# A change to a kernel

A Trainium2 kernel in Tile. Each change is traced through the code before it is run; then its result is given, and at the end why.

## The reference

~~~python
import jax, jax.numpy as jnp
from jax import lax
import numpy as np
D_MODEL = 1024
BATCH = 1
SEQ = 512
DEPTH = 1
DEC_BATCH = 1
DEC_SEQ = 64
PAST_LEN = 512
CHUNK = 64
D_A = D_MODEL
D_B = D_MODEL
CONV_A_WIDTH = 3
CONV_B_WIDTH = 31
D_FF = 2816
D_IN = 3 * D_A + 2 * D_B + 2 * D_MODEL
EPS = 1e-6
kernel_name = "hybrid_streaming_conv_encoder_step"
def rms_norm(x, g):
    xf = x.astype(jnp.float32)
    y = xf * lax.rsqrt(jnp.mean(xf * xf, axis=-1, keepdims=True) + EPS)
    return (y * g.astype(jnp.float32)).astype(x.dtype)
def layer_norm(x, g, b):
    xf = x.astype(jnp.float32)
    mu = jnp.mean(xf, axis=-1, keepdims=True)
    var = jnp.mean(jnp.square(xf - mu), axis=-1, keepdims=True)
    y = (xf - mu) * lax.rsqrt(var + EPS)
    return (y * g.astype(jnp.float32) + b.astype(jnp.float32)).astype(x.dtype)
def swiglu_ffn(x, w_gate_up, w_down):
    gate, up = jnp.split(x @ w_gate_up, 2, axis=-1)
    return (jax.nn.silu(gate) * up) @ w_down
def causal_depthwise_conv(x, hist, w):
    width = w.shape[0]
    xp = jnp.concatenate([hist.astype(x.dtype), x], axis=1)
    y = lax.conv_general_dilated(
        xp, w[:, None, :].astype(x.dtype), window_strides=(1,), padding="VALID",
        dimension_numbers=("NWC", "WIO", "NWC"), feature_group_count=x.shape[-1])
    new_hist = xp[:, xp.shape[1] - (width - 1):]
    return y, new_hist
def encoder_layer(x, hist_a, hist_b, ffn1_norm, ffn1_w_gate_up, ffn1_w_down, mix_norm, w_in,
                  conv_a_w, conv_b_w, conv_b_bias, conv_b_ln_g, conv_b_ln_b,
                  w_a_out, w_b_out, w_out, ffn2_norm, ffn2_w_gate_up, ffn2_w_down):
    x = x + 0.5 * swiglu_ffn(rms_norm(x, ffn1_norm), ffn1_w_gate_up, ffn1_w_down)
    h = rms_norm(x, mix_norm)
    p = h @ w_in
    cuts = [D_A, 2 * D_A, 3 * D_A, 3 * D_A + 2 * D_B, 3 * D_A + 2 * D_B + D_MODEL]
    a_b, a_c, a_v, b_u, gate_a, gate_b = jnp.split(p, cuts, axis=-1)
    a_conv, new_a = causal_depthwise_conv(a_c * a_v, hist_a, conv_a_w)
    y_a = (a_b * a_conv) @ w_a_out
    glu = b_u[..., :D_B] * jax.nn.sigmoid(b_u[..., D_B:])
    b_conv, new_b = causal_depthwise_conv(glu, hist_b, conv_b_w)
    b_act = jax.nn.silu(layer_norm(b_conv + conv_b_bias, conv_b_ln_g, conv_b_ln_b))
    y_b = b_act @ w_b_out
    merged = jax.nn.sigmoid(gate_a) * y_a + jax.nn.sigmoid(gate_b) * y_b
    x = x + merged @ w_out
    x = x + 0.5 * swiglu_ffn(rms_norm(x, ffn2_norm), ffn2_w_gate_up, ffn2_w_down)
    return x, new_a, new_b
def setup_inputs(seed: int = 0) -> dict:
    key = jax.random.key(seed)
    k = jax.random.split(key, 24)
    f32 = jnp.float32
    def nrm(kk, shape, scale):
        return jax.random.normal(kk, shape, f32) * scale
    def gain(kk, shape):
        return 1.0 + 0.02 * jax.random.normal(kk, shape, f32)
    L = DEPTH
    return {
        "x_prompt": nrm(k[0], (BATCH, SEQ, D_MODEL), 1.0),
        "x_sample": nrm(k[1], (DEC_BATCH, DEC_SEQ, D_MODEL), 1.0),
        "cache_conv_a": nrm(k[2], (L, DEC_BATCH, CONV_A_WIDTH - 1, D_A), 1.0),
        "cache_conv_b": nrm(k[3], (L, DEC_BATCH, CONV_B_WIDTH - 1, D_B), 1.0),
        "ffn1_norm": gain(k[4], (L, D_MODEL)),
        "ffn1_w_gate_up": nrm(k[5], (L, D_MODEL, 2 * D_FF), D_MODEL ** -0.5),
        "ffn1_w_down": nrm(k[6], (L, D_FF, D_MODEL), D_FF ** -0.5),
        "mix_norm": gain(k[7], (L, D_MODEL)),
        "w_in": nrm(k[8], (L, D_MODEL, D_IN), D_MODEL ** -0.5),
        "conv_a_w": nrm(k[9], (L, CONV_A_WIDTH, D_A), CONV_A_WIDTH ** -0.5),
        "conv_b_w": nrm(k[10], (L, CONV_B_WIDTH, D_B), CONV_B_WIDTH ** -0.5),
        "conv_b_bias": nrm(k[11], (L, D_B), 0.02),
        "conv_b_ln_g": gain(k[12], (L, D_B)),
        "conv_b_ln_b": nrm(k[13], (L, D_B), 0.02),
        "w_a_out": nrm(k[14], (L, D_A, D_MODEL), D_A ** -0.5),
        "w_b_out": nrm(k[15], (L, D_B, D_MODEL), D_B ** -0.5),
        "w_out": nrm(k[16], (L, D_MODEL, D_MODEL), D_MODEL ** -0.5),
        "ffn2_norm": gain(k[17], (L, D_MODEL)),
        "ffn2_w_gate_up": nrm(k[18], (L, D_MODEL, 2 * D_FF), D_MODEL ** -0.5),
        "ffn2_w_down": nrm(k[19], (L, D_FF, D_MODEL), D_FF ** -0.5),
        "final_norm": gain(k[20], (D_MODEL,)),
    }
def reference(x_prompt, x_sample, cache_conv_a, cache_conv_b, ffn1_norm, ffn1_w_gate_up,
              ffn1_w_down, mix_norm, w_in, conv_a_w, conv_b_w, conv_b_bias, conv_b_ln_g,
              conv_b_ln_b, w_a_out, w_b_out, w_out, ffn2_norm, ffn2_w_gate_up, ffn2_w_down,
              final_norm):
    xp, xs = x_prompt, x_sample
    pa, pb, sa, sb = [], [], [], []
    for l in range(DEPTH):
        w = (ffn1_norm[l], ffn1_w_gate_up[l], ffn1_w_down[l], mix_norm[l], w_in[l],
             conv_a_w[l], conv_b_w[l], conv_b_bias[l], conv_b_ln_g[l], conv_b_ln_b[l],
             w_a_out[l], w_b_out[l], w_out[l], ffn2_norm[l], ffn2_w_gate_up[l], ffn2_w_down[l])
        zero_a = jnp.zeros((xp.shape[0], CONV_A_WIDTH - 1, D_A), xp.dtype)
        zero_b = jnp.zeros((xp.shape[0], CONV_B_WIDTH - 1, D_B), xp.dtype)
        xp, hpa, hpb = encoder_layer(xp, zero_a, zero_b, *w)
        xs, hsa, hsb = encoder_layer(xs, cache_conv_a[l], cache_conv_b[l], *w)
        pa.append(hpa); pb.append(hpb); sa.append(hsa); sb.append(hsb)
    y_prompt = rms_norm(xp, final_norm)
    y_sample = rms_norm(xs, final_norm)
    new_conv_a_prompt = jnp.stack(pa, axis=0)
    new_conv_b_prompt = jnp.stack(pb, axis=0)
    new_conv_a_sample = jnp.stack(sa, axis=0)
    new_conv_b_sample = jnp.stack(sb, axis=0)
    return (y_prompt, y_sample, new_conv_a_prompt, new_conv_b_prompt, new_conv_a_sample, new_conv_b_sample)
_drawn_inputs = setup_inputs
def setup_inputs(seed=0):
    import zlib
    import numpy as np
    out = dict(_drawn_inputs(seed))
    spreads = {}
    factors = {'ffn1_norm': 4.79,
     'conv_b_bias': 5.01,
     'conv_b_ln_g': 46.387,
     'conv_b_ln_b': 45.075,
     'ffn2_norm': 8.0,
     'final_norm': 8.704,
     'cache_conv_a': 5.662}
    for name, (base, spread) in spreads.items():
        noise = np.random.default_rng([zlib.crc32(name.encode()), seed]).standard_normal(out[name].shape)
        drawn = base * np.exp(spread * noise) if base else spread * noise
        out[name] = __import__('jax').numpy.asarray(drawn.astype(out[name].dtype))
    for name, factor in factors.items():
        out[name] = (out[name] * factor).astype(out[name].dtype)
    return out
~~~

## The kernel

This version passes the check below.

~~~python
from contextlib import ExitStack, contextmanager
import concourse.bass as bass
import concourse.tile as tile
from concourse import mybir
from concourse._compat import with_exitstack
F32 = mybir.dt.float32
F32R = mybir.dt.float32r
I32 = mybir.dt.int32
AF = mybir.ActivationFunctionType
ALU = mybir.AluOpType
P = 128
D = 1024
KT = D // P
DFF = 2816
FT = DFF // P
SEQ = 512
DSEQ = 64
T = SEQ + DSEQ
H = T // 2
EPS = 1e-6
WA, WB = 3, 31
HA, HB = WA - 1, WB - 1
LA = HA + SEQ + HA + DSEQ
LB = HB + SEQ + HB + DSEQ
R_N1, R_NM, R_N2, R_NF = 0, 1, 2, 3
R_CA = 4
R_CB = R_CA + WA
R_BIAS = R_CB + WB
R_LG, R_LB = R_BIAS + 1, R_BIAS + 2
R_HA = R_LB + 1
R_HB = R_HA + HA
NPAR = R_HB + HB
NHIST = 2 * HB + 2 * HA
GROUPS = (range(0, FT // 2), range(FT // 2, FT))
LATE = range(5, KT)
FIRST_KS = (1, 3, 4)
FIRST_AT = (1, 3)
WARM = 10
@with_exitstack
def tile_encoder_step(
    ctx: ExitStack,
    tc: tile.TileContext,
    x, params, ffn1_gu, ffn1_dn, w_in, w_a_out, w_b_out, w_out, ffn2_gu, ffn2_dn,
    y, hist,
):
    nc = tc.nc
    cpool = ctx.enter_context(tc.tile_pool(name="cpool", bufs=1))
    wraw = ctx.enter_context(tc.tile_pool(name="wraw", bufs=3))
    wsp = ctx.enter_context(tc.tile_pool(name="wsp", bufs=3))
    act = ctx.enter_context(tc.tile_pool(name="act", bufs=42))
    conv = ctx.enter_context(tc.tile_pool(name="conv", bufs=KT))
    tmp = ctx.enter_context(tc.tile_pool(name="tmp", bufs=4))
    rpool = ctx.enter_context(tc.tile_pool(name="rpool", bufs=1))
    mmps = ctx.enter_context(tc.tile_pool(name="mmps", bufs=3, space=bass.MemoryType.PSUM))
    auxps = ctx.enter_context(tc.tile_pool(name="auxps", bufs=2, space=bass.MemoryType.PSUM))
    uid = [0]
    def nm(s):
        uid[0] += 1
        return f"{s}_{uid[0]}"
    def atile(dt=F32, n=T):
        return act.tile([P, LB], dt, tag="act", name=nm("act"))[:, :n]
    def ctile():
        return conv.tile([P, T], F32, tag="c", name=nm("c"))
    def ttile():
        return tmp.tile([P, T], F32, tag="tmp", name=nm("tmp"))
    def psum2():
        return mmps.tile([P, 2, 512], F32, tag="mm", name=nm("mm"))
    def halves(ap):
        return ap.rearrange("p (s n) -> p s n", s=2)
    def half(ap, s):
        return ap[:, s * H : (s + 1) * H]
    @contextmanager
    def background():
        at = tc.cur_priority
        tc.cur_priority = at + 1_000_000
        yield
        tc.cur_priority = at
    ones = cpool.tile([P, P], F32, tag="ones", name="ones")
    nc.gpsimd.memset(ones, 1.0)
    ones_r = cpool.tile([P, P], F32R, tag="ones_r", name="ones_r")
    eps = cpool.tile([P, 1], F32, tag="eps", name="eps")
    nc.gpsimd.memset(eps, EPS)
    prm_src = params.rearrange("p (r j) -> p r j", j=KT)
    gains = cpool.tile([P, R_CA, KT], F32, tag="gains", name="gains")
    nc.scalar.dma_start(gains, prm_src[:, :R_CA, :])
    prm = cpool.tile([P, NPAR - R_CA, KT], F32, tag="prm", name="prm")
    hst = cpool.tile([P, KT, NHIST], F32, tag="hst", name="hst")
    X = [cpool.tile([P, T], F32, tag=f"x{j}", name=f"x{j}") for j in range(KT)]
    def table(func):
        t = cpool.tile([P, 1], F32, tag="table", name=nm("table"))
        nc.scalar.activation(t, eps, func)
    table(AF.Silu)
    nc.scalar.copy(ones_r, ones)
    warm = auxps.tile([P, 512], F32, tag="aux", name="warm")
    for _ in range(WARM):
        nc.tensor.matmul(warm[:, :P], ones, ones, start=True, stop=True)
    def par(j, r, n=1):
        return gains[:, r : r + n, j] if r < R_CA else prm[:, r - R_CA : r - R_CA + n, j]
    class Stream:
        def __init__(self, ahead):
            self.src, self.ready, self.ahead, self.done = [], {}, ahead, 0
        def add(self, w, row0, k, col0, eng="dve", kept=False):
            ap = w[0, row0 : row0 + k * P, col0 : col0 + P].rearrange("(k p) n -> p k n", p=P)
            self.src.append((ap, k, eng, kept))
            return len(self.src) - 1
        def prep(self):
            n = self.done
            self.done += 1
            ap, k, eng, kept = self.src[n]
            raw = wraw.tile([P, KT, P], F32, tag="raw", name=nm("raw"))[:, :k, :]
            nc.sync.dma_start(raw, ap)
            if kept:
                hi, lo = (atile(F32R, k * P).rearrange("p (k n) -> p k n", n=P) for _ in range(2))
            else:
                hi, lo = (
                    wsp.tile([P, KT, P], F32R, tag=t, name=nm(t))[:, :k, :] for t in ("whi", "wlo")
                )
            nc.scalar.copy(hi, raw)
            e = nc.gpsimd if eng == "pool" else nc.vector
            e.tensor_tensor(lo, raw, hi.bitcast(F32), op=ALU.subtract)
            self.ready[n] = (hi, lo)
        def get(self, n):
            while self.done < min(len(self.src), n + 1 + self.ahead):
                self.prep()
            return self.ready.pop(n)
    ws = Stream(2)
    plan = {}
    def plan_tile(name, w, row0, ks, col0, **how):
        plan[name] = []
        for k in ks:
            plan[name].append(ws.add(w, row0, k, col0, **how))
            row0 += k * P
    FIRST = [("f1", "g", 0), ("f1", "u", 0), ("f1", "g", 1)]
    def gu_col(part, i):
        return i * P + (DFF if part == "u" else 0)
    def plan_ffn(f, gu, dn):
        for g, grp in enumerate(GROUPS):
            for i in grp:
                for part in "gu":
                    if (f, part, i) not in plan:
                        plan_tile((f, part, i), gu, 0, (KT,), gu_col(part, i))
            for j in range(KT):
                kept = f == "f2" and g == 1 and j in LATE
                plan_tile(
                    (f, "d", g, j), dn, grp[0] * P, (4, 4, 3) if kept else (6, 5), j * P, kept=kept
                )
    for name in FIRST:
        plan[name] = []
    row = 0
    for k in FIRST_KS:
        for name in FIRST:
            plan[name].append(ws.add(ffn1_gu, row, k, gu_col(*name[1:]), kept=True))
        row += k * P
    plan_ffn("f1", ffn1_gu, ffn1_dn)
    for j in range(KT):
        for b in (4, 3):
            plan_tile(("p", b, j), w_in, 0, (KT,), b * D + j * P)
    for j in range(KT):
        for b in (1, 2, 0):
            plan_tile(("p", b, j), w_in, 0, (KT,), b * D + j * P, eng="pool")
    for j in range(KT):
        plan_tile(("p", 5, j), w_in, 0, (KT,), 5 * D + j * P, eng="pool")
        plan_tile(("ya", j), w_a_out, 0, (KT,), j * P, eng="pool")
    for j in range(KT):
        plan_tile(("p", 6, j), w_in, 0, (KT,), 6 * D + j * P, eng="pool")
    for j in range(KT):
        plan_tile(("yb", j), w_b_out, 0, (KT,), j * P)
    for j in range(KT):
        plan_tile(("o", j), w_out, 0, (KT,), j * P)
    plan_ffn("f2", ffn2_gu, ffn2_dn)
    def mm(ps, w, kk, xs, first, last, parts=(0, 1)):
        (whi, wlo), (xh, xl) = w, xs
        for n, (a, b) in enumerate(((whi, xh), (whi, xl), (wlo, xh))):
            for s in parts:
                nc.tensor.matmul(
                    ps[:, s, :H], a[:, kk, :], half(b, s),
                    start=first and n == 0, stop=last and n == 2,
                )
    def chunks(name):
        got = []
        for n in plan[name]:
            w = ws.get(n)
            got += [(w, kk) for kk in range(ws.src[n][1])]
        return got
    early = {}
    def product(name, xs):
        if name in early:
            return early.pop(name)[:, :, :H]
        ps = psum2()
        k = 0
        for n in plan[name]:
            w = ws.get(n)
            for kk in range(ws.src[n][1]):
                mm(ps, w, kk, xs[k], k == 0, k == len(xs) - 1)
                k += 1
        return ps[:, :, :H]
    def split(v):
        hi, lo = atile(F32R), atile(F32R)
        nc.scalar.copy(hi, v)
        nc.vector.tensor_tensor(lo, v, hi.bitcast(F32), op=ALU.subtract)
        return hi, lo
    def split_scaled(v, g):
        hi, lo = atile(F32R), atile(F32R)
        nc.scalar.activation(hi, v, AF.Copy, scale=g)
        nc.vector.scalar_tensor_tensor(lo, v, g, hi.bitcast(F32), op0=ALU.mult, op1=ALU.subtract)
        return hi, lo
    class Sum:
        def __init__(self):
            self.acc = rpool.tile([P, T], F32, tag="acc", name=nm("acc"), bufs=2)
            self.n, self.last = 0, None
        def out(self):
            self.n += 1
            if self.n == 1:
                return self.acc
            self.last = ttile()
            return self.last
        def add(self, e):
            if 1 < self.n < KT:
                e.tensor_tensor(self.acc, self.acc, self.last, op=ALU.add)
        def square(self, v, adds, by=None):
            if by is nc.gpsimd:
                by.tensor_tensor(self.out(), v, v, op=ALU.mult)
            else:
                nc.scalar.activation(self.out(), v, AF.Square)
            self.add(adds)
        def plain(self, v):
            self.n += 1
            if self.n == 1:
                nc.gpsimd.tensor_copy(self.acc, v)
            elif self.n < KT:
                nc.gpsimd.tensor_tensor(self.acc, self.acc, v, op=ALU.add)
            else:
                self.last = v
        def total(self, s):
            p = auxps.tile([P, 512], F32, tag="aux", name=nm("aux"))[:, :H]
            nc.tensor.matmul(p, ones, half(self.acc, s), start=True, stop=False)
            nc.tensor.matmul(p, ones, half(self.last, s), start=False, stop=True)
            return p
    def rsqrt(out, a, scr):
        nc.vector.tensor_scalar(
            out.bitcast(I32), a.bitcast(I32), -0.5, 1597463007.0, op0=ALU.mult, op1=ALU.add
        )
        for _ in range(3):
            nc.vector.scalar_tensor_tensor(scr, out, -0.5, out, op0=ALU.mult, op1=ALU.mult)
            nc.vector.tensor_tensor(scr, scr, a, op=ALU.mult)
            nc.vector.scalar_tensor_tensor(out, scr, 1.5, out, op0=ALU.add, op1=ALU.mult)
    def rstd(total, parts=(0, 1)):
        a = ttile()
        r = rpool.tile([P, T], F32, tag="r", name=nm("r"), bufs=2)
        for s in parts:
            nc.vector.tensor_scalar(
                half(a, s), total.total(s), 1.0 / D, EPS, op0=ALU.mult, op1=ALU.add
            )
        span = slice(parts[0] * H, (parts[-1] + 1) * H)
        rsqrt(r[:, span], a[:, span], ttile()[:, span])
        return r
    ss = Sum()
    xg = []
    for j in range(KT):
        nc.sync.dma_start(X[j], x[j * P : (j + 1) * P, :])
        if j == 0:
            for _ in FIRST:
                ws.prep()
        xg.append(split_scaled(X[j], par(j, R_N1)))
        if j in FIRST_AT:
            for _ in FIRST:
                ws.prep()
    nc.sync.dma_start(prm, prm_src[:, R_CA:, :])
    for j in range(KT):
        ss.square(X[j], nc.vector, nc.scalar if j % 2 else nc.gpsimd)
    first = {name: psum2() for name in FIRST}
    firstw = {}
    for name in FIRST:
        firstw[name] = []
        for n in plan[name]:
            w = ws.ready.pop(n)
            firstw[name] += [(w, kk) for kk in range(ws.src[n][1])]
    for k in range(KT):
        if k == 5:
            R1 = rstd(ss)
        for name in FIRST:
            w, kk = firstw[name][k]
            mm(first[name], w, kk, xg[k], k == 0, k == KT - 1)
    early.update(first)
    def update(j, ps):
        nc.vector.scalar_tensor_tensor(halves(X[j]), ps, 0.5, halves(X[j]), op0=ALU.mult, op1=ALU.add)
    def ffn(f, xg, sums, finish, R=None):
        for g, grp in enumerate(GROUPS):
            hs = []
            for i in grp:
                t = ttile()
                ps = product((f, "g", i), xg)
                if R is None:
                    R = rstd(sums)
                nc.vector.tensor_tensor(halves(t), ps, halves(R), op=ALU.mult)
                nc.scalar.activation(t, t, AF.Silu)
                nc.gpsimd.tensor_tensor(t, t, R, op=ALU.mult)
                ps = product((f, "u", i), xg)
                nc.vector.tensor_tensor(halves(t), ps, halves(t), op=ALU.mult)
                hs.append(split(t))
            if g == 0:
                for j in range(KT):
                    update(j, product((f, "d", g, j), hs))
            else:
                finish(hs)
    def finish1(hs):
        for j in range(KT):
            update(j, product(("f1", "d", 1, j), hs))
            nxg.append(split_scaled(X[j], par(j, R_NM)))
            nss.square(X[j], nc.gpsimd)
    nss, nxg = Sum(), []
    ffn("f1", xg, ss, finish1, R1)
    ss, xg = nss, nxg
    def gated(name, xs, t, dst, h):
        ps = product(name, xs)
        for d0, s, n0, n in ((h, 0, 0, H), (h + H, 1, 0, SEQ - H), (2 * h + SEQ, 1, SEQ - H, DSEQ)):
            nc.vector.tensor_tensor(
                dst[:, d0 : d0 + n], ps[:, s, n0 : n0 + n], t[:, s * H + n0 : s * H + n0 + n],
                op=ALU.mult,
            )
    def history(dst, h, j, r_h, col):
        nc.gpsimd.memset(dst[:, :h], 0.0)
        nc.gpsimd.tensor_copy(dst[:, h + SEQ : 2 * h + SEQ], par(j, r_h, h))
    def keep_history(src, h, length, j, col):
        nc.gpsimd.tensor_copy(hst[:, j, col : col + h], src[:, SEQ : SEQ + h])
        nc.gpsimd.tensor_copy(hst[:, j, col + h : col + 2 * h], src[:, length - h : length])
    lnsum = Sum()
    R = None
    C = []
    for j in range(KT):
        t = ttile()
        ps = product(("p", 4, j), xg)
        if R is None:
            R = rstd(ss)
        nc.vector.tensor_tensor(halves(t), ps, halves(R), op=ALU.mult)
        nc.scalar.activation(t, t, AF.Sigmoid)
        nc.gpsimd.tensor_tensor(t, t, R, op=ALU.mult)
        G = atile(F32, LB)
        history(G, HB, j, R_HB, 0)
        gated(("p", 3, j), xg, t, G, HB)
        keep_history(G, HB, LB, j, 0)
        with background():
            N = LB - HB
            w = [
                conv.tile([P, LB], F32, tag="w", name=nm("w"), bufs=2)[:, :N] for _ in range(2)
            ]
            for k in range(WB):
                wk, gk, tap = w[k % 2], G[:, k : k + N], par(j, R_CB + k)
                if k == 0:
                    nc.vector.tensor_scalar(wk, gk, tap, par(j, R_BIAS), op0=ALU.mult, op1=ALU.add)
                elif k == 1:
                    nc.vector.tensor_scalar(wk, gk, tap, None, op0=ALU.mult)
                else:
                    nc.vector.scalar_tensor_tensor(wk, gk, tap, wk, op0=ALU.mult, op1=ALU.add)
            c = ctile()
            for o, i, n in ((0, 0, SEQ), (SEQ, HB + SEQ, DSEQ)):
                nc.vector.tensor_tensor(
                    c[:, o : o + n], w[0][:, i : i + n], w[1][:, i : i + n], op=ALU.add
                )
            lnsum.plain(c)
        C.append(c)
    AB = []
    R2 = rpool.tile([P, T], F32, tag="r2", name="r2")
    nc.gpsimd.tensor_tensor(R2, R, R, op=ALU.mult)
    for j in range(KT):
        t = ttile()
        ps = product(("p", 1, j), xg)
        nc.vector.tensor_tensor(halves(t), ps, halves(R2), op=ALU.mult)
        G = atile(F32, LA)
        history(G, HA, j, R_HA, 2 * HB)
        gated(("p", 2, j), xg, t, G, HA)
        keep_history(G, HA, LA, j, 2 * HB)
        N = LA - HA
        w = atile(F32, N)
        nc.scalar.activation(w, G[:, 0:N], AF.Copy, scale=par(j, R_CA))
        for k in range(1, WA):
            nc.vector.scalar_tensor_tensor(
                w, G[:, k : k + N], par(j, R_CA + k), w, op0=ALU.mult, op1=ALU.add
            )
        ps = product(("p", 0, j), xg)
        a = ttile()
        nc.vector.tensor_tensor(halves(a), ps, halves(R), op=ALU.mult)
        for o, i, n in ((0, 0, SEQ), (SEQ, HA + SEQ, DSEQ)):
            nc.vector.tensor_tensor(a[:, o : o + n], a[:, o : o + n], w[:, i : i + n], op=ALU.mult)
        AB.append(split(a))
    nc.scalar.dma_start(hist.rearrange("(j p) n -> p j n", p=P), hst)
    M, SGB, BA = [], [], []
    def center():
        mu = ttile()
        for s in range(2):
            nc.scalar.mul(half(mu, s), lnsum.total(s), 1.0 / D)
        var = Sum()
        for j in range(KT):
            nc.vector.tensor_tensor(C[j], C[j], mu, op=ALU.subtract)
            var.square(C[j], nc.vector if j % 2 else nc.gpsimd)
        return var
    def swish(j, RL):
        nc.vector.tensor_tensor(C[j], C[j], RL, op=ALU.mult)
        t = ttile()
        nc.scalar.activation(t, C[j], AF.Sigmoid, scale=par(j, R_LG), bias=par(j, R_LB))
        nc.vector.tensor_scalar(C[j], C[j], par(j, R_LG), par(j, R_LB), op0=ALU.mult, op1=ALU.add)
        nc.vector.tensor_tensor(t, t, C[j], op=ALU.mult)
        BA.append(split(t))
    for j in range(KT):
        if j == KT - 3:
            var = center()
        t = ttile()
        ps = product(("p", 5, j), xg)
        nc.vector.tensor_tensor(halves(t), ps, halves(R), op=ALU.mult)
        nc.scalar.activation(t, t, AF.Sigmoid)
        ps = product(("ya", j), AB)
        m = atile()
        nc.vector.tensor_tensor(halves(m), ps, halves(t), op=ALU.mult)
        M.append(m)
    RL = rstd(var)
    for j in range(KT):
        sg = atile()
        ps = product(("p", 6, j), xg)
        nc.vector.tensor_tensor(halves(sg), ps, halves(R), op=ALU.mult)
        nc.scalar.activation(sg, sg, AF.Sigmoid)
        SGB.append(sg)
        if 2 <= j < 7:
            swish(j - 2, RL)
    for j in range(5, KT):
        swish(j, RL)
    MS = []
    for j in range(KT):
        ps = product(("yb", j), BA)
        nc.vector.tensor_tensor(halves(SGB[j]), ps, halves(SGB[j]), op=ALU.mult)
        nc.vector.tensor_tensor(M[j], M[j], SGB[j], op=ALU.add)
        MS.append(split(M[j]))
    ss = Sum()
    xg = []
    for j in range(KT):
        ps = product(("o", j), MS)
        nc.vector.tensor_tensor(halves(X[j]), ps, halves(X[j]), op=ALU.add)
        xg.append(split_scaled(X[j], par(j, R_N2)))
        ss.square(X[j], nc.gpsimd)
    def finish2(hs):
        fsum = Sum()
        for j in range(LATE[0]):
            update(j, product(("f2", "d", 1, j), hs))
            fsum.square(X[j], nc.gpsimd)
        late = {}
        ydst = y.rearrange("(q a p) t -> q p a t", a=2, p=P)
        for s in range(2):
            fsum.n = LATE[0]
            for j in LATE:
                if s == 0:
                    late[j] = chunks(("f2", "d", 1, j))
                ps = psum2()
                for k, (w, kk) in enumerate(late[j]):
                    mm(ps, w, kk, hs[k], k == 0, k == len(hs) - 1, parts=(s,))
                xj = half(X[j], s)
                nc.vector.scalar_tensor_tensor(xj, ps[:, s, :H], 0.5, xj, op0=ALU.mult, op1=ALU.add)
                sq = half(fsum.out(), s)
                nc.scalar.activation(sq, xj, AF.Square)
                if j < KT - 1:
                    nc.gpsimd.tensor_tensor(half(fsum.acc, s), half(fsum.acc, s), sq, op=ALU.add)
            ys = []
            for q in range(KT // 2):
                yt = atile()
                for a in range(2):
                    nc.scalar.activation(
                        half(yt, a), half(X[2 * q + a], s), AF.Copy, scale=par(2 * q + a, R_NF)
                    )
                ys.append(yt)
            RF = half(rstd(fsum, (s,)), s)
            for q, yt in enumerate(ys):
                e = nc.gpsimd if q == 1 else nc.vector
                for a in range(2):
                    e.tensor_tensor(half(yt, a), half(yt, a), RF, op=ALU.mult)
                d = nc.scalar if q % 2 else nc.sync
                d.dma_start(ydst[q, :, :, s * H : (s + 1) * H], halves(yt))
    ffn("f2", xg, ss, finish2)
_WEIGHTS = [
    'ffn1_w_gate_up', 'ffn1_w_down', 'w_in', 'w_a_out', 'w_b_out', 'w_out', 'ffn2_w_gate_up',
    'ffn2_w_down',
]
def kernel(**inputs):
    import numpy as _np
    import concourse.bacc as _bacc
    import concourse.tile as _tile
    from concourse import mybir as _mybir
    from concourse.bass_utils import run_bass_kernel_spmd as _run
    def rows(name):
        return _np.asarray(inputs[name]).reshape(-1, D)
    x = _np.ascontiguousarray(_np.concatenate([rows('x_prompt'), rows('x_sample')]).T)
    params = _np.concatenate([rows(n) for n in (
        'ffn1_norm', 'mix_norm', 'ffn2_norm', 'final_norm', 'conv_a_w', 'conv_b_w', 'conv_b_bias',
        'conv_b_ln_g', 'conv_b_ln_b', 'cache_conv_a', 'cache_conv_b')])
    params = _np.ascontiguousarray(
        params.reshape(NPAR, KT, P).transpose(2, 0, 1)).reshape(P, NPAR * KT)
    nc = _bacc.Bacc("TRN2", target_bir_lowering=False, num_devices=1)
    arrays, args = {}, []
    given = {'x': x, 'params': params}
    given.update((n, _np.ascontiguousarray(inputs[n])) for n in _WEIGHTS)
    for name, a in given.items():
        arrays[f"in_{name}_dram"] = a
        args.append(nc.dram_tensor(f"in_{name}_dram", a.shape, _mybir.dt.from_np(a.dtype), kind="ExternalInput").ap())
    for name, shape in (("y", (D, T)), ("hist", (D, NHIST))):
        args.append(nc.dram_tensor(f"out_{name}_dram", shape, F32, kind="ExternalOutput").ap())
    with _tile.TileContext(nc) as tc:
        tile_encoder_step(tc, *args)
    r = _run(nc, [arrays], core_ids=[0]).results[0]
    y = _np.ascontiguousarray(r["out_y_dram"].T)
    hist = _np.ascontiguousarray(r["out_hist_dram"].T)[None, None]
    b, a = 2 * HB, 2 * HB + HA
    return (
        y[None, :SEQ], y[None, SEQ:],
        hist[:, :, b:a], hist[:, :, :HB], hist[:, :, a:], hist[:, :, HB:b],
    )
~~~

## The check

Each version is built for the chip and then run in the instruction-level simulator with its race detector on. The run must end, and the outputs must be finite and agree with the reference within bounds. A version can fail by a data race, a semaphore race, a deadlock, NaN or inf, wrong values, a read of memory that it has not written, or a refusal by the build. The simulator fills memory that was never written with NaN and refuses most reads of bytes that still belong to an earlier tile. Tile gives a tile its slot at its first write; tiles of one tag take their slots in the order in which the code first writes them, while other ready work may be reordered; a deadlock over slots is found when the kernel is built.

## Change 1, to the kernel above

~~~diff
--- before.py
+++ after.py
@@ -36,6 +36,7 @@
 FIRST_KS = (1, 3, 4)
 FIRST_AT = (1, 3)
 WARM = 10
+POOL_TAPS = 11
 @with_exitstack
 def tile_encoder_step(
     ctx: ExitStack,
@@ -47,7 +48,7 @@
     cpool = ctx.enter_context(tc.tile_pool(name="cpool", bufs=1))
     wraw = ctx.enter_context(tc.tile_pool(name="wraw", bufs=3))
     wsp = ctx.enter_context(tc.tile_pool(name="wsp", bufs=3))
-    act = ctx.enter_context(tc.tile_pool(name="act", bufs=42))
+    act = ctx.enter_context(tc.tile_pool(name="act", bufs=38))
     conv = ctx.enter_context(tc.tile_pool(name="conv", bufs=KT))
     tmp = ctx.enter_context(tc.tile_pool(name="tmp", bufs=4))
     rpool = ctx.enter_context(tc.tile_pool(name="rpool", bufs=1))
@@ -157,12 +158,12 @@
             plan_tile(("p", b, j), w_in, 0, (KT,), b * D + j * P)
     for j in range(KT):
         for b in (1, 2, 0):
-            plan_tile(("p", b, j), w_in, 0, (KT,), b * D + j * P, eng="pool")
-    for j in range(KT):
-        plan_tile(("p", 5, j), w_in, 0, (KT,), 5 * D + j * P, eng="pool")
-        plan_tile(("ya", j), w_a_out, 0, (KT,), j * P, eng="pool")
-    for j in range(KT):
-        plan_tile(("p", 6, j), w_in, 0, (KT,), 6 * D + j * P, eng="pool")
+            plan_tile(("p", b, j), w_in, 0, (KT,), b * D + j * P)
+    for j in range(KT):
+        plan_tile(("p", 5, j), w_in, 0, (KT,), 5 * D + j * P)
+        plan_tile(("ya", j), w_a_out, 0, (KT,), j * P)
+    for j in range(KT):
+        plan_tile(("p", 6, j), w_in, 0, (KT,), 6 * D + j * P)
     for j in range(KT):
         plan_tile(("yb", j), w_b_out, 0, (KT,), j * P)
     for j in range(KT):
@@ -327,6 +328,45 @@
     lnsum = Sum()
     R = None
     C = []
+    pool_taps, dve_taps = [], []
+    def taps_of(j, G):
+        N = LB - HB
+        w = []
+        def tap(k):
+            gk, t = G[:, k : k + N], par(j, R_CB + k)
+            n = k - POOL_TAPS
+            if k == 0:
+                w.append(conv.tile([P, LB], F32, tag="wp", name=nm("wp"), bufs=2)[:, :N])
+                nc.scalar.activation(w[0], gk, AF.Identity, scale=t, bias=par(j, R_BIAS))
+            elif n < 0:
+                v = conv.tile([P, LB], F32, tag="pt", name=nm("pt"), bufs=2)[:, :N]
+                nc.scalar.activation(v, gk, AF.Copy, scale=t)
+                nc.gpsimd.tensor_tensor(w[0], w[0], v, op=ALU.add)
+            elif n < 2:
+                w.append(conv.tile([P, LB], F32, tag="w", name=nm("w"), bufs=2)[:, :N])
+                if n == 0:
+                    nc.vector.scalar_tensor_tensor(w[1], gk, t, w[0], op0=ALU.mult, op1=ALU.add)
+                else:
+                    nc.vector.tensor_scalar(w[2], gk, t, None, op0=ALU.mult)
+            else:
+                v = w[1 + n % 2]
+                nc.vector.scalar_tensor_tensor(v, gk, t, v, op0=ALU.mult, op1=ALU.add)
+        def total():
+            c = ctile()
+            for o, i, n in ((0, 0, SEQ), (SEQ, HB + SEQ, DSEQ)):
+                nc.vector.tensor_tensor(
+                    c[:, o : o + n], w[1][:, i : i + n], w[2][:, i : i + n], op=ALU.add
+                )
+            lnsum.plain(c)
+            C.append(c)
+        for k in range(WB):
+            (pool_taps if k < POOL_TAPS else dve_taps).append(lambda k=k: tap(k))
+        dve_taps.append(total)
+    def fill(dve=4, pool=3):
+        for _ in range(min(pool, len(pool_taps))):
+            pool_taps.pop(0)()
+        for _ in range(min(dve, len(dve_taps))):
+            dve_taps.pop(0)()
     for j in range(KT):
         t = ttile()
         ps = product(("p", 4, j), xg)
@@ -335,37 +375,21 @@
         nc.vector.tensor_tensor(halves(t), ps, halves(R), op=ALU.mult)
         nc.scalar.activation(t, t, AF.Sigmoid)
         nc.gpsimd.tensor_tensor(t, t, R, op=ALU.mult)
+        fill()
         G = atile(F32, LB)
         history(G, HB, j, R_HB, 0)
         gated(("p", 3, j), xg, t, G, HB)
         keep_history(G, HB, LB, j, 0)
-        with background():
-            N = LB - HB
-            w = [
-                conv.tile([P, LB], F32, tag="w", name=nm("w"), bufs=2)[:, :N] for _ in range(2)
-            ]
-            for k in range(WB):
-                wk, gk, tap = w[k % 2], G[:, k : k + N], par(j, R_CB + k)
-                if k == 0:
-                    nc.vector.tensor_scalar(wk, gk, tap, par(j, R_BIAS), op0=ALU.mult, op1=ALU.add)
-                elif k == 1:
-                    nc.vector.tensor_scalar(wk, gk, tap, None, op0=ALU.mult)
-                else:
-                    nc.vector.scalar_tensor_tensor(wk, gk, tap, wk, op0=ALU.mult, op1=ALU.add)
-            c = ctile()
-            for o, i, n in ((0, 0, SEQ), (SEQ, HB + SEQ, DSEQ)):
-                nc.vector.tensor_tensor(
-                    c[:, o : o + n], w[0][:, i : i + n], w[1][:, i : i + n], op=ALU.add
-                )
-            lnsum.plain(c)
-        C.append(c)
-    AB = []
+        taps_of(j, G)
+        fill()
     R2 = rpool.tile([P, T], F32, tag="r2", name="r2")
     nc.gpsimd.tensor_tensor(R2, R, R, op=ALU.mult)
+    AB = []
     for j in range(KT):
         t = ttile()
         ps = product(("p", 1, j), xg)
         nc.vector.tensor_tensor(halves(t), ps, halves(R2), op=ALU.mult)
+        fill()
         G = atile(F32, LA)
         history(G, HA, j, R_HA, 2 * HB)
         gated(("p", 2, j), xg, t, G, HA)
@@ -377,12 +401,14 @@
             nc.vector.scalar_tensor_tensor(
                 w, G[:, k : k + N], par(j, R_CA + k), w, op0=ALU.mult, op1=ALU.add
             )
+        fill()
         ps = product(("p", 0, j), xg)
         a = ttile()
         nc.vector.tensor_tensor(halves(a), ps, halves(R), op=ALU.mult)
         for o, i, n in ((0, 0, SEQ), (SEQ, HA + SEQ, DSEQ)):
             nc.vector.tensor_tensor(a[:, o : o + n], a[:, o : o + n], w[:, i : i + n], op=ALU.mult)
         AB.append(split(a))
+        fill()
     nc.scalar.dma_start(hist.rearrange("(j p) n -> p j n", p=P), hst)
     M, SGB, BA = [], [], []
     def center():
@@ -402,26 +428,33 @@
         nc.vector.tensor_tensor(t, t, C[j], op=ALU.mult)
         BA.append(split(t))
     for j in range(KT):
-        if j == KT - 3:
+        fill(6)
+        if j == KT - 1:
+            fill(len(dve_taps), len(pool_taps))
             var = center()
         t = ttile()
         ps = product(("p", 5, j), xg)
         nc.vector.tensor_tensor(halves(t), ps, halves(R), op=ALU.mult)
         nc.scalar.activation(t, t, AF.Sigmoid)
         ps = product(("ya", j), AB)
-        m = atile()
+        if j < KT - 2:
+            m = atile()
+        else:
+            m = conv.tile([P, LB], F32, tag="w", name=nm("w"), bufs=2)[:, :T]
         nc.vector.tensor_tensor(halves(m), ps, halves(t), op=ALU.mult)
         M.append(m)
-    RL = rstd(var)
-    for j in range(KT):
+        fill(6)
+    for j in range(KT):
+        if j == 2:
+            RL = rstd(var)
         sg = atile()
         ps = product(("p", 6, j), xg)
         nc.vector.tensor_tensor(halves(sg), ps, halves(R), op=ALU.mult)
         nc.scalar.activation(sg, sg, AF.Sigmoid)
         SGB.append(sg)
-        if 2 <= j < 7:
-            swish(j - 2, RL)
-    for j in range(5, KT):
+        if j >= 3:
+            swish(j - 3, RL)
+    for j in range(KT - 3, KT):
         swish(j, RL)
     MS = []
     for j in range(KT):
~~~

### Trace

1. The diff, in order.
   - `POOL_TAPS = 11` is new.
   - Pool `act` goes from 42 to 38 slots.
   - The streams for `("p",1/2/0/5/6,j)` and `("ya",j)` lose `eng="pool"`, so their `lo` subtraction moves to VectorE.
   - `taps_of`, `fill`, `pool_taps` and `dve_taps` are new. They use new tags `wp` (2 slots) and `pt` (2 slots) in `conv`, beside the existing `w` (2) and `c` (8).
   - The `background()` tap block in the `("p",4/3,j)` loop is removed and replaced by queued closures. `fill()` calls are spread over three loops.
   - `center()` moves from j=5 to j=7. `m` for j=6 and 7 comes from tag `w`.
   - `rstd(var)` moves to j=2 of the `("p",6)` loop, and `swish` lags by 3.

2. Space, in bytes per partition, with 2544 padded to 2560. cpool: 512+512+32+128+2208+2048+18432+32 = 23904. wraw 12288, wsp 24576, act 38*2560 = 97280. conv: c 18432, w 5120, wp 5120, pt 5120. tmp 9216, rpool 11520. The sum is 212576, against about 208 KiB = 212992. Four act slots were traded for four conv slots, so the total equals the old one. It fits.

3. Operands. `nc.scalar.activation(w[0], gk, AF.Identity, scale=t, bias=...)` takes SBUF tiles and two `[P, 1]` operands, and ACTIVATE computes func(scale*in+bias). `AF.Copy` with an AP scale has the same form as in `split_scaled`. The GpSimd add touches only SBUF. The moved `lo` subtractions read `raw` and `hi`, both in SBUF. All are legal.

4. Act slots in ffn1. The kept first chunks take 3*3*2 = 18 and `xg` takes 16, giving 34. Group 0 needs 16 + 22 = 38. Group 1 also peaks at 38, since the old `hs` are last read in the down products. In `finish1`, `hs` 22 plus `nxg` 16 is 38. Each count fits.

5. Act slots in the mixer. Queue totals: pool 8*11 = 88, VectorE 8*(20+1) = 168. Fills with a non-empty queue number 15 in the first loop (the first of j=0 finds empty lists), so 60 VectorE closures and 45 pool closures are emitted. The second loop has 24 fills, bringing VectorE to 156 and pool to all 88. The third loop's j=0 adds 12, reaching 168.
   - Peak in loop 2 at j=7: 16 + 14 + 2 (G6, G7) + 2 transient, plus 2 for the split, within 38.
   - Loop 3: 16 + 16 + 6 = 38, because `m` for j=6 and 7 goes to `w`, whose tap tiles ended at j=0.
   - `("p",6)` loop at j=7: 16 + 6 + 8 + 8 = 38 before `swish(4)`, whose splits follow the last read of `xg`.

   These close.

6. Act slots in `finish2`. `hs` 22 plus late chunks 3*3*2 = 18 makes 40, above 38. Does this deadlock? The last chunk of `late[7]` lacks two slots. `late[5]` is released once the s=1, j=5 matmuls are done. Those need `late[5]`, `hs` and a PSUM tile of tag `mm`. The s=0, j=7 tile can already be first written from chunk 0, and the s=1, j=5 tile takes the slot left by s=0, j=5. No `act` or `tmp` tile stands before those matmuls, so they are ready work and may be moved ahead. Six slots then come free. The cycle is not forced; a residual risk remains, since it rests on reordering.

7. Now the values of the taps. `for k in range(WB): (pool_taps if k < POOL_TAPS else dve_taps).append(...)` puts k=0..10 in one list and k=11..30 plus `total` in the other. `w[0]` must hold the bias and taps 0..10 when `w[1] = G*tap11 + w[0]` is emitted, as `nc.vector.scalar_tensor_tensor(w[1], gk, t, w[0], ...)` reads it there and nowhere else. Does `fill` ensure that?

8. Trip j=0: `taps_of(0, G)` and then `fill()` with dve=4, pool=3. The first `for` pops k=0, 1, 2, so `w[0]` = bias + taps 0..2. The second `for` pops k=11, 12, 13, 14 at once. k=11 has n=0, so `w[1]` = tap 11 + `w[0]`, with only taps 0..2 inside. The guard is `min(dve, len(dve_taps))`, a count of what is queued; nothing compares progress with `pool_taps`.

9. What happens to taps 3..10 of j=0? Fills 2, 3 and 4 emit `nc.gpsimd.tensor_tensor(w[0], w[0], v, op=ALU.add)` for k=3..10 after the read. Tile orders these writes behind the VectorE read as write-after-read, so no race arises; their sums simply go nowhere. `total` adds `w[1]` and `w[2]` only. C[0] lacks 8 of 31 taps.

10. Trip j=1: its k=11 is VectorE closure 22, emitted in fill 6 (closures 21 to 24). By then 18 pool taps are out, 11 for j=0 and 7 for j=1 (k=0..6). C[1] lacks taps 7..10. Trip j=2: its k=11 is closure 43, in fill 11, with 33 pool taps out, exactly complete. Last trip j=7: closure 148 falls in fill 37, when all 88 are out. So j=0 and j=1 are wrong on every schedule, and the rest are right.

11. Is a name missing at code time? `w[0]` exists when k=11 of j=0 is called, since k=0 ran in the same `fill`. `w[2]` is appended at n=1 after `w[1]`. No Python error hides the fault, and every read sees written data, so no NaN follows.

12. Remaining places. `wp` with 2 slots: j=2's tile comes at pool closure 23 (fill 8), after j=0's last use at fill 4. `center()` at j=7 follows every `total`, and `lnsum.plain` has run 8 times, so `last` is C[7]. `var.last` stays in `tmp` from loop 3 until `rstd(var)` at j=2, taking one slot of 4 while each trip needs one `t`; `swish` starts at j=3. These close.

13. Size of the error: 256 of 1024 channels miss 8 or 4 taps out of 31, each tap weight about 31^-0.5. Layer norm over channels and a gain near 46 carry this through `w_b_out` into `y`, far above rounding.

14. Weighing: the only thing that could come earlier is the slot shortage of step 6, which ready matmuls can resolve. The lost taps are certain in program order, finite and large. The forecast is a completed run with wrong values in `y`.

Verdict before the run: it gives wrong values (chance of passing: 3 in 100).

### Result

The version gave wrong values.

~~~text
output 0 (1, 512, 1024): relative error 2.325e-01 (under 2e-2 is asked for); farthest at (0, 382, 426): 0.9297166466712952 for -10.569268226623535
output 1 (1, 64, 1024): relative error 2.486e-01 (under 2e-2 is asked for); farthest at (0, 17, 890): 1.5538923740386963 for -9.425622940063477
output 2 (1, 1, 2, 1024): relative error 1.347e-06 (under 2e-2 is asked for); farthest at (0, 0, 0, 527): -3.1118674278259277 for -3.1118760108947754
output 3 (1, 1, 30, 1024): relative error 1.054e-06 (under 2e-2 is asked for); farthest at (0, 0, 9, 438): -0.44284865260124207 for -0.4428520202636719
output 4 (1, 1, 2, 1024): relative error 1.296e-06 (under 2e-2 is asked for); farthest at (0, 0, 0, 793): -2.4177358150482178 for -2.417742967605591
output 5 (1, 1, 30, 1024): relative error 1.062e-06 (under 2e-2 is asked for); farthest at (0, 0, 4, 565): -1.240447759628296 for -1.2404508590698242
~~~

## Trying a fix

Steps 8 to 10 found it: C[0] lacks taps 3..10 and C[1] taps 7..10, giving errors 2.325e-01 and 2.486e-01 in outputs 0 and 1, with the histories intact. The repair must emit a trip's remaining pool taps before its k=11 closure reads w[0].

~~~diff
--- before.py
+++ after.py
@@ -333,7 +333,12 @@
         N = LB - HB
         w = []
+        emitted = []
         def tap(k):
             gk, t = G[:, k : k + N], par(j, R_CB + k)
             n = k - POOL_TAPS
+            if n < 0:
+                emitted.append(k)
+            while n == 0 and len(emitted) < POOL_TAPS:
+                pool_taps.pop(0)()
             if k == 0:
                 w.append(conv.tile([P, LB], F32, tag="wp", name=nm("wp"), bufs=2)[:, :N])
~~~

The drain pops only the trip's own closures, since the list is first in, first out. Only j=0 needs it, for 8 taps; VectorE closures keep their places, so the act counts stand. Pool taps run earlier: the wp tile of j=6 now comes in fill 21, before j=4's k=11 in fill 22. That read does not depend on the new tile and can go ahead. Slot order is the remaining risk; passing is likely. Chance of passing: 88 in 100.

The patched version passed the check.

The pass confirms that draining before the k=11 read cures the lost taps; the patched version was not run on a chip. The VectorE closure rate is kept; the pool limit of 3 closures is given up in fill 1, which emits 11. The forecast names only j=6's `wp` tile. That of j=7 also comes early: closure 78 in fill 25, before j=5's k=11 in fill 27. The build found no deadlock over either.

## Why change 1 failed

The rule comes from the code: `w[0]` enters the sum once, at k=11, so every pool closure of the same j must be emitted before that closure. The earlier kernel ran all taps on VectorE in tap order, into the two sums `w[k % 2]`, and added these only after the last tap. A chip would lose the same taps, since the emitted program itself was wrong.

The trace in hindsight. The forecast of wrong values was right, and steps 7 to 10 decided it. One clause of step 12 is false, without effect: the trips j=0 to 2 of the `("p",6)` loop need no `t`, since `sg` is an `atile()`. Step 12 also counts `wp` only for j=2. In the failing version j=7's tile, pool closure 78, was already emitted in fill 26, before j=5's k=11, closure 106, in fill 27.

The runs settle step 6's doubt, which rested on reordering: the build found no slot deadlock, and the patched version keeps `bufs=38` and the same `finish2`. The histories' agreement bears out only the columns of `G` that `keep_history` copies. Which channels of C were wrong is not printed by any run; it follows from the code alone.

To carry over. When one ordered chain is split into two queues drained at separate rates, find the operation that takes one queue's partial result into the other and count both queues at that point for every item. Which items fall short depends on the two rates and on when each item is queued; here it is the first two, by 8 and 4 taps.
